# A change to a kernel

A Trainium2 kernel in raw Bass. Each change is traced through the code before it is run; then its result is given, and at the end why.

## The inputs

From the reference program:

~~~python
D_MODEL = 1024
BATCH = 1
SEQ = 512
DEPTH = 1
DEC_BATCH = 8
DEC_SEQ = 1
PAST_LEN = 4096
PAGE_SIZE = 128
CHUNK_A = 128
A_WIDTH = D_MODEL
A_HEADS = 8
A_HEAD_DIM = A_WIDTH // A_HEADS
B_HEADS = 4
B_KEY_DIM = D_MODEL // 2
B_VAL_DIM = D_MODEL
B_HK = B_KEY_DIM // B_HEADS
B_HV = B_VAL_DIM // B_HEADS
GATE_RANK = 16
GATE_NORMALIZER = 16.0
CHUNK_B = 64
N_MEM = 256
C_HEADS = 4
C_WIDTH = D_MODEL
C_HD = C_WIDTH // C_HEADS
N_BRANCH = 3
EPS = 1e-6
IN_SIZES = (A_WIDTH, A_WIDTH, A_WIDTH, B_KEY_DIM, B_KEY_DIM, B_VAL_DIM, GATE_RANK,
            B_VAL_DIM, C_WIDTH, C_WIDTH, N_BRANCH * D_MODEL)
IN_COLS = sum(IN_SIZES)
kernel_name = "gated_parallel_gmlp_gla_memxattn_step"
_drawn_inputs = setup_inputs
def setup_inputs(seed: int = 0) -> dict:
    key = jax.random.key(seed)
    ks = jax.random.split(key, 24)
    f32 = jnp.float32
    nrm = lambda k, shape, sc: jax.random.normal(k, shape, f32) * sc
    return {
        "x_prompt": nrm(ks[0], (BATCH, SEQ, D_MODEL), 1.0),
        "x_sample": nrm(ks[1], (DEC_BATCH, DEC_SEQ, D_MODEL), 1.0),
        "state_gla": nrm(ks[2], (DEPTH, DEC_BATCH, B_HEADS, B_HK, B_HV), 0.5),
        "cache_mem_k": nrm(ks[3], (DEPTH, DEC_BATCH, N_MEM, C_HEADS, C_HD), 1.0),
        "cache_mem_v": nrm(ks[4], (DEPTH, DEC_BATCH, N_MEM, C_HEADS, C_HD), 1.0),
        "mem_prompt": nrm(ks[5], (BATCH, N_MEM, D_MODEL), 1.0),
        "g_norm": 1.0 + nrm(ks[6], (DEPTH, D_MODEL), 0.05),
        "w_in": nrm(ks[7], (DEPTH, D_MODEL, IN_COLS), D_MODEL ** -0.5),
        "b_gate": nrm(ks[8], (DEPTH, N_BRANCH * D_MODEL), 0.1),
        "w_s": nrm(ks[9], (DEPTH, A_HEADS, CHUNK_A, CHUNK_A), CHUNK_A ** -0.5),
        "b_s": 1.0 + nrm(ks[10], (DEPTH, A_HEADS, CHUNK_A), 0.1),
        "ln_v_g": 1.0 + nrm(ks[11], (DEPTH, A_WIDTH), 0.05),
        "ln_v_b": nrm(ks[12], (DEPTH, A_WIDTH), 0.05),
        "w_g_up": nrm(ks[13], (DEPTH, GATE_RANK, B_KEY_DIM), GATE_RANK ** -0.5),
        "b_g": nrm(ks[14], (DEPTH, B_KEY_DIM), 0.1),
        "gn_g": 1.0 + nrm(ks[15], (DEPTH, B_HV), 0.05),
        "g_mem": 1.0 + nrm(ks[16], (DEPTH, D_MODEL), 0.05),
        "w_mem_kv": nrm(ks[17], (DEPTH, D_MODEL, 2 * C_WIDTH), D_MODEL ** -0.5),
        "w_branch": nrm(ks[18], (DEPTH, N_BRANCH, A_WIDTH, D_MODEL), A_WIDTH ** -0.5),
        "w_out": nrm(ks[19], (DEPTH, D_MODEL, D_MODEL), D_MODEL ** -0.5),
        "g_final": 1.0 + nrm(ks[20], (D_MODEL,), 0.05),
    }
def setup_inputs(seed=0):
    import zlib
    import numpy as np
    out = dict(_drawn_inputs(seed))
    spreads = {}
    factors = {'b_gate': 3.911, 'b_s': 2.957, 'gn_g': 4.042, 'cache_mem_k': 3.839, 'cache_mem_v': 3.033}
    for name, (base, spread) in spreads.items():
        noise = np.random.default_rng([zlib.crc32(name.encode()), seed]).standard_normal(out[name].shape)
        drawn = base * np.exp(spread * noise) if base else spread * noise
        out[name] = __import__('jax').numpy.asarray(drawn.astype(out[name].dtype))
    for name, factor in factors.items():
        out[name] = (out[name] * factor).astype(out[name].dtype)
    return out
~~~

## The kernel

This version passes the check below. Parts that the changes do not touch are left out, as marked.

~~~python
from contextlib import ExitStack
import concourse.bass as bass
from concourse import mybir
ALU = mybir.AluOpType
ACT = mybir.ActivationFunctionType
F32 = mybir.dt.float32
F32R = mybir.dt.float32r
AX_X = mybir.AxisListType.X
P = 128
D = 1024
KT = D // P
T = 512
NT = T // P
B = 8
TT = T + B
HALF = TT // 2
MEM = 256
MT = MEM // P
BH, BK, BV = 4, 128, 256
CH = 4
# ... lines 21 to 24 left out
EPS = 1e-6
# ... lines 26 to 35 left out
O_GA = O_CZ + D
O_GB = O_GA + D
O_GC = O_GB + D
NAMES = ["K", "V", "QK", "BV", "BZ", "CQ", "GB", "AZ", "PB", "AV", "AU", "GA", "PA", "CZ", "GC", "PC", "OUT"]
# ... lines 40 to 48 stand in the diff
    if isinstance(value, int) and value <= 0:
        return
    eng.wait_ge(sem, value)
def over_block(eng, name, body):
    if name in IRREGULAR:
        for it in range(2):
            body(it, first(name) + 4 * it)
# ... lines 56 to 58 left out
def bass_gated_parallel_step(nc, x_prompt, x_sample, state_gla, cache_mem_k, cache_mem_v,
# ... lines 60 to 76 left out
    with ExitStack() as ctx:
        def sb(name, shape, dt=F32):
# ... lines 79 to 90 left out
        def sem(name):
            if name not in sems:
                sems[name] = ctx.enter_context(nc.semaphore(name))
            return sems[name]
        h_hi = sb("h_hi", [P, KT, TT], F32R)
        h_lo = sb("h_lo", [P, KT, TT], F32R)
        x_hi = sb("x_hi", [P, KT, TT], F32R)
        x_lo = sb("x_lo", [P, KT, TT], F32R)
# ... lines 99 to 101 left out
        raw = sb("raw", [P, 2, KT, 2 * P])
        w_hi = sb("w_hi", [P, 4, KT, P], F32R)
        w_lo = sb("w_lo", [P, 4, KT, P], F32R)
        stage = sb("stage", [P, 2, TT])
        (att, (tok,)) = overlay(
            [("k_hi", [P, 2, MEM], F32R), ("k_lo", [P, 2, MEM], F32R),
             ("v_hi", [P, MT, CD], F32R), ("v_lo", [P, MT, CD], F32R),
             ("pT_hi", [P, MT, T], F32R), ("pT_lo", [P, MT, T], F32R)],
            [("tok", [P, NT, D], F32)])
        k_hi, k_lo, v_hi, v_lo, pT_hi, pT_lo = att
        ((gd_hi, gd_lo, gd_raw), (work,)) = overlay(
            [("gd_hi", [P, KT, P], F32R), ("gd_lo", [P, KT, P], F32R), ("gd_raw", [P, KT, P], F32)],
            [("work", [P, 3840], F32)])
        state = sb("state", [P, BH, BV])
        stok = sb("stok", [B, D])
# ... lines 117 to 128 left out
        ssq, rstd = small[:, 0:8], small[:, 8:16]
# ... lines 130 to 138 left out
        eps_col = small[:, 70:71]
        def piece(base, at, shape):
            n = 1
            for s in shape:
                n *= s
            v = base[:, at:at + n]
            if len(shape) == 2:
                v = v.rearrange("p (a b) -> p a b", b=shape[1])
            if len(shape) == 3:
                v = v.rearrange("p (a b c) -> p a b c", b=shape[1], c=shape[2])
            return v
# ... lines 150 to 178 left out
        xs_in = mz_flat[0:B, 0:D]
        junk = mz_flat[:, D:2 * D]
        x_in = piece(t1_flat, 0, (NT, D))
# ... lines 182 to 184 left out
        pz = piece(work, 3592, (MT, B, 2 * CH))
        sc = piece(work, 3744, (MT, B * CH))
        sel = piece(work, 3808, (CH, 2, 4))
        o_sb = piece(work, 2 * D, (D,))
        v_slots = [work[:, 0:D], work[:, D:2 * D]] + [tok[:, (i - 2) % 4, :] for i in range(2, B * MT)]
        q_raw = piece(work, 0, (2, T))
        k_raw = piece(work, 1024, (2, MEM))
# ... lines 192 to 202 stand in the diff
        p67_4 = p67[:, :, :].rearrange("p a (b c) -> p (a b) c", c=256)
        def mem_bank(k):
            return (p45, p67)[k // 2 % 2][:, k % 2, 0:MEM]
        w_loaded = [sem("w_loaded0"), sem("w_loaded1")]
        hi_ready = sem("hi_ready")
        split_done = sem("split_done")
        prod_done = sem("prod_done")
        evac_done = sem("evac_done")
        tr_done = sem("tr_done")
        tr_used = sem("tr_used")
        stage_used = sem("stage_used")
        spilled = {n: [sem(f"{n}_spilled0"), sem(f"{n}_spilled1")] for n in ("K", "CQ")}
# ... lines 215 to 219 left out
        def _(sp):
            sp.dma_start(mem_in, mem_prompt[0].rearrange("(n p) d -> p n d", p=P)).then_inc(sem("mem_loaded"), 16)
            sp.dma_start(raw[:, 0], source["K"][:, 0:256].rearrange("(k p) c -> p k c", p=P)).then_inc(w_loaded[0], 16)
            sp.dma_start(raw[:, 1], source["K"][:, 256:512].rearrange("(k p) c -> p k c", p=P)).then_inc(w_loaded[1], 16)
            sp.dma_start(x_in, x_prompt[0].rearrange("(n p) d -> p n d", p=P)).then_inc(sem("x_loaded"), 16)
            for name in NAMES:
                def body(it, g):
                    for s in range(2):
                        wait(sp, split_done, g + 2 * s - 2)
                        src = source[name][:, bass.ds(it * 512 + 256 * s, 256)]
                        sp.dma_start(raw[:, s], src.rearrange("(k p) c -> p k c", p=P)).then_inc(w_loaded[s], 16)
                if name == "K":
                    body(1, 4)
# ... lines 233 to 241 stand in the diff
            def link(*instructions):
                for ins in instructions:
                    ins.then_inc(sem("pool_link"), 1)
                steps[0] += len(instructions)
                pool.wait_ge(sem("pool_link"), steps[0])
            with nc.allow_non_contiguous_dma(reason="parameters by channel, a few KB"):
                pool.dma_start(gm1[:, :], g_mem[0].rearrange("(k p) -> p k", p=P)).then_inc(sem("gm_loaded"), 16)
                pool.dma_start(xs_in, x_sample.rearrange("b t d -> (b t) d")).then_inc(sem("start_loaded"), 16)
# ... lines 250 to 256 left out
            with nc.allow_non_contiguous_dma(reason="parameters by channel, a few KB"):
                pool.dma_start(bg1[:, :], b_gate[0].rearrange("(k p) -> p k", p=P)).then_inc(sem("params_loaded"), 16)
                pool.dma_start(gnc[:, :], gn_g[0].rearrange("(k p) -> p k", p=P)).then_inc(sem("params_loaded"), 16)
                pool.dma_start(w00[:, :], w_s[0, :, 0, 0:1].rearrange("h o -> o h").broadcast_to([P, AH])).then_inc(sem("params_loaded"), 16)
# ... lines 261 to 264 left out
            for j in range(KT):
                pool.wait_ge(evac_done, j + 1)
                pool.dma_start(scr_kT[:, j, :], stage[:, j % 2, 0:MEM]).then_inc(spilled["K"][j % 2], 16)
            pool.wait_ge(tr_used, KT)
# ... lines 269 to 314 left out
            for i in range(B * MT):
# ... lines 316 to 320 left out
                src = cache_mem_k[0, i // 2].rearrange("(n p) h d -> p n (h d)", p=P)[:, i % 2, :]
# ... lines 322 to 333 left out
            pool.dma_start(vn_sample.rearrange("l b t h c -> (l b t) (h c)"), stok[:, :]).then_inc(sem("vns_stored"), 16)
            def load_v(i):
                g, m, j = i // 8, i // 4 % 2, i % 4
                src = cache_mem_v[0, 4 * g + j].rearrange("(n p) h d -> p n (h d)", p=P)[:, m, :]
                loaded = sem("vc_first_loaded") if i < 2 else sem(f"ring_loaded{(i - 2) % 4}")
                pool.dma_start(v_slots[i], src).then_inc(loaded, 16)
# ... lines 340 to 349 left out
            for n in range(2):
                pool.wait_ge(spilled["K"][n], 16 * KT // 2)
                pool.wait_ge(spilled["CQ"][n], 16 * KT // 2)
# ... lines 353 to 360 left out
            pool.dma_start(x_in, x_prompt[0].rearrange("(n p) d -> p n d", p=P)).then_inc(sem("end_loaded"), 16)
            pool.dma_start(gf_bc, g_final.rearrange("(a d) -> a d", a=1).broadcast_to([P, D])).then_inc(sem("end_loaded"), 16)
            pool.wait_ge(sem("merged"), 2 * KT)
# ... lines 364 to 378 stand in the diff
            steps = [0]
            def link(*instructions):
                for ins in instructions:
                    ins.then_inc(sem("act_link"), 1)
                steps[0] += len(instructions)
                act.wait_ge(sem("act_link"), steps[0])
            def hi(t, j, pair_loads):
                if isinstance(t, int) and t >= NTILES:
                    return
                act.wait_ge(w_loaded[j // 2], pair_loads)
                wait(act, prod_done, t - 3)
                A(w_hi[:, j], raw[:, j // 2, :, (j % 2) * P:(j % 2 + 1) * P], ACT.Copy).then_inc(hi_ready, 1)
# ... lines 391 to 397 left out
            A(rstd[:, 0:MT], ssq[:, 0:MT], ACT.Sqrt, scale=1.0 / D, bias=eps_col[:, :]).then_inc(sem("rt_mem"), 1)
# ... lines 399 to 401 left out
            for k in range(KT):
                act.wait_ge(sem("memT_done"), k + 1)
                A(x_hi[:, k, 0:MEM], mem_bank(k), ACT.Copy, scale=gm1[:, k:k + 1]).then_inc(sem("memT_hi"), 1)
# ... lines 405 to 417 left out
            def evac(name, it, j, g):
# ... lines 419 to 421 left out
                src = mm[:, j % 2, :, 0:HALF]
# ... lines 423 to 456 left out
            def hooks(name, c):
                if name in ("K", "V"):
# ... lines 459 to 464 left out
                    elif w == XN + KT + 1:
                        act.wait_ge(sem("params_loaded"), 64)
                        A(gd_hi[:, :, :], gd_raw[:, :, :], ACT.Copy).then_inc(sem("gd_hi_ready"), 1)
                    elif w == XN + KT:
                        act.wait_ge(sem("xsT_full"), 1)
                        A(h_hi[:, :, T:TT], hs[:, :, :], ACT.Copy).then_inc(sem("xT_hi"), 1)
# ... lines 471 to 477 left out
                if name == "GB" and c == 4:
                    gla_out_hi(NT - 1)
                    sample_gates()
                if name == "AZ" and c == 6:
                    act.wait_ge(sem("obs_full"), 2)
                    A(x_hi[:, :, T:TT], mz[:, :, T:TT], ACT.Copy).then_inc(sem("obs_hi"), 1)
                if name == "AU" and c == 2:
# ... lines 485 to 492 stand in the diff
                u = KT * (BLK[name] - BLK["CZ"]) + c
                if 0 <= u < 16:
                    h, step = divmod(u, 4)
# ... lines 496 to 503 left out
                    if u == KT - 1:
                        act.wait_ge(sem("ocz_ready"), 1)
                        A(x_hi[:, :, T:TT], t1[:, :, T:TT], ACT.Copy).then_inc(sem("oc_hi"), 1)
# ... lines 507 to 564 left out
            def ln_root(n):
                rows = P if n < NT else B
                act.wait_ge(sem("ln_mv"), n + 1)
                A(lstd[0:rows, :], mv[0:rows, 1:2], ACT.Sqrt, bias=eps_col[0:rows, :]).then_inc(sem("ln_rt"), 1)
            def decode_exp():
                act.wait_ge(sem("dmx"), 1)
                A(p32, p67[0:B * CH, 0, 0:MEM], ACT.Exp, scale=C_SCALE, bias=dstat[0:B * CH, 1:2],
                  accum_out=dstat[0:B * CH, 2:3]).then_inc(sem("dexp"), 1)
            def att_hi(h):
                act.wait_ge(prod_done, first("PA") + KT)
# ... lines 575 to 579 left out
                A(x_hi[:, 2 * h:2 * h + 2, 0:T], q_raw, ACT.Copy).then_inc(sem("ap_hi"), 1)
                act.wait_ge(sem("att_loaded"), 48 * (h + 1))
                A(k_hi[:, :, :], k_raw, ACT.Copy).then_inc(sem("ap_hi"), 1)
                act.wait_ge(sem("att_loaded"), 48 * (h + 1))
                A(v_hi[:, :, :], v_raw, ACT.Copy).then_inc(sem("ap_hi"), 1)
            def att_exp(h):
# ... lines 586 to 588 left out
                for n in range(NT):
                    A(prob[:, n, :], p45_4[:, n, :], ACT.Exp, scale=C_SCALE, bias=nmx[:, n:n + 1],
                      accum_out=den[:, n:n + 1]).then_inc(sem("aexp"), 1)
            def att_p(h):
                act.wait_ge(sem("apT_done"), h + 1)
                A(pT_hi[:, :, :], p67[:, :, :], ACT.Copy).then_inc(sem("apT_hi"), 1)
# ... lines 595 to 608 stand in the diff
                    A(gdT[0:RANK, :].rearrange("p (a b) -> p a b", a=2), p67[0:RANK, :, 0:HALF], ACT.Copy).then_inc(sem("gdT_ready"), 1)
                if name == "V":
                    for s in range(2):
                        act.wait_ge(spilled["K"][s], 16 * KT // 2)
                if name == "QK":
                    act.wait_ge(sem("xT_done"), KT + 1)
                if name == "BZ":
# ... lines 616 to 620 left out
                if name == "PB":
                    act.wait_ge(sem("ss_ready"), BH * (B - 1))
                    for s in range(2):
                        act.wait_ge(spilled["CQ"][s], 16 * KT // 2)
                if name == "AV":
                    act.wait_ge(stage_used, ST["PB"] + KT)
                if name == "AU":
                    act.wait_ge(tr_done, TR["AV"] + KT)
                if name == "GA":
                    act.wait_ge(sem("wsT_ready"), 1)
                    act.wait_ge(sem("dpT_done"), 1)
                if name == "CZ":
                    act.wait_ge(sem("mix_lo"), AH)
# ... lines 634 to 641 stand in the diff
                        hi(g + j + 2, nj, (it + 2 * BLK[name] + (1 if j < 2 else 2)) * 16)
                        if name in IRREGULAR:
                            before_evac(name, 4 * it + j)
                        evac(name, it, j, g)
                        if name == "PC":
                            c = it * 4 + j
                            act.wait_ge(sem("merged"), c + (KT + 1))
                            A(h_hi[:, bass.ds(c, 1), :], mz[:, bass.ds(c, 1), :], ACT.Copy).then_inc(sem("m_hi"), 1)
# ... lines 650 to 667 stand in the diff
            def three(out, w, x, first_mm, last_mm):
                MM(out, w[0], x[1], start=first_mm, stop=False)
                MM(out, w[1], x[0], start=False, stop=False)
                return MM(out, w[0], x[0], start=False, stop=last_mm)
            def project(name, j, t):
                pe.wait_ge(split_done, t + 1)
                wait(pe, evac_done, t - 1)
                xh, xl = (x_hi, x_lo) if name in ("K", "V", "PB", "PA", "PC") else (h_hi, h_lo)
                if name in ("K", "V"):
                    spans = [(0, MEM)]
# ... lines 678 to 685 stand in the diff
                        pe.wait_ge(sem("mix_lo"), k + 1)
                    for wp, xp in ((w_hi, xl), (w_lo, xh), (w_hi, xh)):
                        for a, (c0, c1) in enumerate(spans):
                            ins = MM(mm[:, j % 2, a, 0:c1 - c0], wp[:, j, k, :], xp[:, k, c0:c1],
                                     start=(k == 0 and wp is w_hi and xp is xl), stop=(k == KT - 1 and wp is w_hi and xp is xh))
                ins.then_inc(prod_done, 1)
            def to_tokens(name, it, j, g):
                c = it * 4 + j
                pe.wait_ge(evac_done, g + j + 1)
                wait(pe, tr_used, c + (TR[name] - 1))
# ... lines 696 to 701 left out
            def hooks(name, c):
                if name in ("K", "V"):
                    w = KT * BLK[name] + c
                    k = w - XN
                    if 0 <= k < KT:
                        pe.wait_ge(sem("x_n"), NT)
                        wait(pe, sem("xT_lo"), k - 1)
# ... lines 709 to 872 left out
            def att_scores(h):
# ... lines 874 to 876 left out
                for n in range(NT):
                    for d in range(2):
                        q = [p[:, 2 * h + d, n * P:(n + 1) * P] for p in (x_hi, x_lo)]
                        ins = three(p45_4[:, n, :], q, (k_hi[:, d, :], k_lo[:, d, :]), d == 0, d == 1)
                ins.then_inc(sem("asc_done"), 1)
            def att_pv(h):
                pe.wait_ge(sem("apT_lo"), h + 1)
                for d in range(2):
                    for m in range(MT):
# ... lines 886 to 891 stand in the diff
                wait(pe, sem("memT_lo"), k - 3)
# ... lines 893 to 899 stand in the diff
                    for k in range(KT):
                        for wp, xp in ((gd_hi, h_lo), (gd_lo, h_hi), (gd_hi, h_hi)):
                            for a in range(2):
                                ins = MM(p67[:, a, 0:HALF], wp[:, k, :], xp[:, k, a * HALF:(a + 1) * HALF],
                                         start=(k == 0 and xp is h_lo), stop=(k == KT - 1 and wp is gd_hi and xp is h_hi))
# ... lines 905 to 911 left out
                def body(it, g):
                    for j in range(4):
                        project(name, j, g + j)
                        if name in TR and j >= 1:
                            to_tokens(name, it, j - 1, g)
                        if name in IRREGULAR:
                            hooks(name, 4 * it + j)
# ... lines 919 to 924 stand in the diff
            steps = [0]
            def link(ins):
                steps[0] += 1
                ins.then_inc(sem("dve_link"), 1)
                dve.wait_ge(sem("dve_link"), steps[0])
            def f32(x):
                return x.bitcast(F32)
            def lo(t, j):
                if isinstance(t, int) and t >= NTILES:
                    return
                dve.wait_ge(hi_ready, t + 1)
                V.tensor_tensor(w_lo[:, j], raw[:, j // 2, :, (j % 2) * P:(j % 2 + 1) * P], f32(w_hi[:, j]),
                                ALU.subtract).then_inc(split_done, 1)
            def post(name, it, j, g):
                c = it * 4 + j
                cs = bass.ds(c * P, P)
                if name in TR:
                    dve.wait_ge(tr_done, c + (TR[name] + 1))
                    src = p45[:, j % 2, :].rearrange("p (n c) -> p n c", c=P)
# ... lines 944 to 952 stand in the diff
                if name in ST:
                    dve.wait_ge(evac_done, g + j + 1)
                    s = stage[:, j % 2, :]
                    row = bass.ds(c, 1)
                    if name == "AU":
                        V.tensor_tensor(t1[:, c, :], t1[:, c, :], s, ALU.mult).then_inc(stage_used, 1)
                    if name == "PB":
                        V.tensor_tensor(mz[:, c, :], gate[:, c, :], s, ALU.mult).then_inc(stage_used, 1)
                    if name in ("PA", "PC"):
                        g2 = gate[:, row, :].rearrange("p o t -> p (o t)")
                        m2 = mz[:, row, :].rearrange("p o t -> p (o t)")
                        V.tensor_tensor(g2, g2, s, ALU.mult).then_inc(stage_used, 1)
                        dve.wait_ge(stage_used, c + (ST[name] + 1))
                        V.tensor_tensor(m2, m2, g2, ALU.add).then_inc(sem("merged"), 1)
                    if name == "PC":
                        dve.wait_ge(sem("m_hi"), c + 1)
                        V.tensor_tensor(h_lo[:, row, :], mz[:, row, :], f32(h_hi[:, row, :]), ALU.subtract).then_inc(sem("m_lo"), 1)
            def hooks(name, c):
                if name in ("K", "V"):
                    w = KT * BLK[name] + c
                    k = w - XN
                    if w == NT - 1:
# ... lines 975 to 977 left out
                        for n in range(NT):
                            V.tensor_scalar(x_in[:, n, :], x_in[:, n, :], rstd[:, n:n + 1], None, ALU.mult).then_inc(sem("x_n"), 1)
# ... lines 980 to 1018 left out
                if name == "AZ" and c == 6:
# ... lines 1020 to 1028 left out
                    V.tensor_tensor(x_lo[:, :, T:TT], mz[:, :, T:TT], f32(x_hi[:, :, T:TT]), ALU.subtract).then_inc(sem("obs_ready"), 1)
                if name == "PB" and c == 1:
                    dve.wait_ge(sem("dq_T"), 1)
                    V.tensor_copy(work[0:B, 2048:2048 + D].rearrange("p (a b) -> p a b", a=2), p67[0:B, :, :]).then_inc(sem("dq_ready"), 1)
                if name == "AV" and c >= 1:
                    decode_scores(range(max(0, 2 * c - 3), 2 * c - 1))
                if name == "AU":
                    if c == 6:
                        dve.wait_ge(sem("wsT_done"), 1)
                        dve.wait_ge(sem("st_stored"), 16)
                        V.scalar_tensor_tensor(out=wsT, in0=p45_8, scalar=1.0 / TRI, in1=tri[:, 1:2, :].broadcast_to([P, AH, P]),
                                               op0=ALU.mult, op1=ALU.mult).then_inc(sem("wsT_ready"), 1)
# ... lines 1041 to 1046 left out
                    if c == 3:
                        dve.wait_ge(sem("dpT_done"), 1)
                        dve.wait_ge(sem("sel_ready"), 1)
                        pT = p67[:, 1, 0:MT * B * CH].rearrange("p (m b h) -> p m b h", b=B, h=CH)
                        for g in range(2):
                            V.tensor_copy(pz[:, :, 4 * g:4 * g + 4, 4 * g:4 * g + 4], pT[:, :, 4 * g:4 * g + 4, :]).then_inc(sem("pm_ready"), 1)
                    if 2 <= c <= NT + 2:
# ... lines 1054 to 1061 stand in the diff
                if name == "CZ" and c == 0:
                    att_lo(0)
                    dve.wait_ge(sem("docs_done"), 1)
                    V.tensor_copy(ocs[:, :, :], p67[:, 0, 0:KT * B].rearrange("p (k b) -> p k b", b=B)).then_inc(sem("ocs_ready"), 1)
                u = KT * (BLK[name] - BLK["CZ"]) + c
                if 0 <= u < 16:
# ... lines 1068 to 1072 left out
                    if step == 1:
                        dve.wait_ge(sem("apT_hi"), h + 1)
                        V.tensor_tensor(pT_lo[:, :, :], p67[:, :, :], f32(pT_hi[:, :, :]), ALU.subtract).then_inc(sem("apT_lo"), 1)
                    if step == 2:
                        dve.wait_ge(sem("apv_done"), h + 1)
                        dve.wait_ge(evac_done, first("CZ") + 2 * h + 2)
                        tc = t1[:, 2 * h:2 * h + 2, 0:T]
                        V.tensor_tensor(tc, p45[:, :, :], tc, ALU.mult).then_inc(sem("oc_full"), 1)
                        n_hi = h + 1 if h < 2 else h + 2
                        dve.wait_ge(sem("oc_hi"), n_hi)
                        V.tensor_tensor(x_lo[:, 2 * h:2 * h + 2, 0:T], tc, f32(x_hi[:, 2 * h:2 * h + 2, 0:T]), ALU.subtract).then_inc(sem("oc_lo"), 1)
                    if u == KT - 1:
                        dve.wait_ge(evac_done, first("CZ") + KT)
                        V.tensor_tensor(t1[:, :, T:TT], t1[:, :, T:TT], ocs[:, :, :], ALU.mult).then_inc(sem("ocz_ready"), 1)
# ... lines 1087 to 1158 left out
            def layer_norm(n):
                rows, r = (tok[:, n, :], P) if n < NT else (stok[:, :], B)
# ... lines 1161 to 1195 left out
            def decode_softmax():
# ... lines 1197 to 1199 left out
                V.tensor_scalar(dstat[0:n, 1:2], dstat[0:n, 0:1], -C_SCALE, None, ALU.mult).then_inc(sem("dmx"), 1)
                dve.wait_ge(sem("dexp"), 1)
                link(V.reciprocal(dstat[0:n, 3:4], dstat[0:n, 2:3]))
                V.tensor_scalar(p32, p32, dstat[0:n, 3:4], None, ALU.mult).then_inc(sem("dp_ready"), 1)
            def att_lo(h):
                for n, (dst, src, top) in enumerate(((x_lo[:, 2 * h:2 * h + 2, 0:T], q_raw, x_hi[:, 2 * h:2 * h + 2, 0:T]),
                                                     (k_lo[:, :, :], k_raw, k_hi[:, :, :]), (v_lo[:, :, :], v_raw, v_hi[:, :, :]))):
                    dve.wait_ge(sem("ap_hi"), 3 * h + n + 1)
                    V.tensor_tensor(dst, src, f32(top), ALU.subtract).then_inc(sem("ap_lo"), 1)
            def att_soft(h):
                dve.wait_ge(sem("asc_done"), h + 1)
                link(V.tensor_reduce(mx, p45_4, AX_X, ALU.max))
                V.tensor_scalar(nmx, mx, -C_SCALE, None, ALU.mult).then_inc(sem("anmx"), 1)
                dve.wait_ge(sem("aexp"), NT * (h + 1))
# ... lines 1214 to 1224 stand in the diff
            V.tensor_tensor_reduce(mz_flat[:, 2 * D:3 * D], mem_in[:, 1, :], mem_in[:, 1, :], 1.0, 0.0, ALU.mult, ALU.add,
                                   ssq[:, 1:2]).then_inc(sem("mem_sq"), 1)
            dve.wait_ge(sem("rt_mem"), 1)
            link(V.reciprocal(rstd[:, 0:MT], rstd[:, 0:MT]))
            for n in range(MT):
                V.tensor_scalar(mem_in[:, n, :], mem_in[:, n, :], rstd[:, n:n + 1], None, ALU.mult).then_inc(sem("mem_n"), 1)
            lo(0, 0)
            lo(1, 1)
            dve.wait_ge(sem("gm_loaded"), 16)
            for k in range(KT):
                dve.wait_ge(sem("memT_hi"), k + 1)
# ... lines 1236 to 1252 stand in the diff
                        post(name, it, j, g)
# ... lines 1254 to 1272 stand in the diff
_OUTS = [((1, 512, 1024), 'float32'), ((8, 1, 1024), 'float32'), ((1, 1, 4, 128, 256), 'float32'),
         ((1, 1, 256, 4, 256), 'float32'), ((1, 1, 256, 4, 256), 'float32'), ((1, 8, 4, 128, 256), 'float32'),
         ((1, 8, 1, 8, 128), 'float32')]
# ... lines 1276 to 1286 left out
    for i, (shape, dtype) in enumerate(_OUTS):
# ... lines 1288 to 1292 left out
~~~

## The check

Each version is built for the chip and then run in the instruction-level simulator with its race detector on. The run must end, and the outputs must be finite and agree with the reference within bounds. A version can fail by a data race, a semaphore race, a deadlock, NaN or inf, wrong values, a read of memory that it has not written, or a refusal by the build. The simulator fills memory that was never written with NaN and refuses most reads of bytes that still belong to an earlier tile.

## Change 1, to the kernel above

~~~diff
--- before.py
+++ after.py
@@ -40,9 +40,9 @@
 BLK = {n: i for i, n in enumerate(NAMES)}
 NTILES = KT * len(NAMES)
 XN = 5
-TR = {n: KT * i for i, n in enumerate(["K", "V", "BV", "AV", "OUT"])}
+TR = {n: KT * i for i, n in enumerate(["K", "V", "BV", "AV"])}
 ST = {n: KT * i for i, n in enumerate(["PB", "AU", "PA", "PC"])}
-IRREGULAR = {"K", "V", "BZ", "CQ", "GB", "AZ", "PB", "AV", "AU", "GA", "PA", "CZ", "GC", "OUT"}
+IRREGULAR = {"K", "V", "BZ", "CQ", "GB", "AZ", "PB", "AV", "AU", "GA", "PA", "CZ", "GC"}
 def first(name):
     return KT * BLK[name]
 def wait(eng, sem, value):
@@ -192,11 +192,16 @@
         v_raw = piece(work, 1536, (MT, CD))
         prob = piece(work, 2048, (NT, MEM))
         gf_bc = piece(work, 0, (D,))
-        osq = piece(work, 2 * D, (NT + 1, KT))
-        junk2 = piece(work, D, (NT + 1, P))
+        osq = piece(work, 2 * D, (NT + 1, 2))
+        obias = piece(work, 2 * D + 16, (NT + 1, 1))
+        o_inv = piece(work, 2 * D + 32, (NT + 1,))
+        sums = gd_lo[:, :, 0:40]
+        s_rest = stage[0:B, 0, 0:512]
+        o_junk = stage[:, 1, 0:512]
         mm = ctx.enter_context(nc.psum_tensor("mm", [P, 2, 2, 512], F32))
         p45 = ctx.enter_context(nc.psum_tensor("p45", [P, 2, 512], F32))
         p67 = ctx.enter_context(nc.psum_tensor("p67", [P, 2, 512], F32))
+        o_bank = [mm[:, n // 2, n % 2, :] for n in range(4)] + [p45[:, 0, :], p45[:, 1, :], p67[:, 0, :], p67[:, 1, :]]
         p45_8 = p45[:, :, :].rearrange("p a (b c) -> p (a b) c", c=P)
         p67_8 = p67[:, :, :].rearrange("p a (b c) -> p (a b) c", c=P)
         p45_4 = p45[:, :, :].rearrange("p a (b c) -> p (a b) c", c=256)
@@ -233,9 +238,15 @@
                 else:
                     with sp.Fori(0, 2) as it:
                         body(it, it * 4 + first(name))
-            for n in range(2):
-                sp.wait_ge(sem("y_ready"), n + 1)
+            for n in range(NT - 1):
+                sp.wait_ge(sem("y_low"), n + 2)
+                sp.wait_ge(sem("y_high"), n + 2)
                 sp.dma_start(y_prompt[0, n * P:(n + 1) * P, :], tok[:, n, :]).then_inc(sem("y_stored_sp"), 16)
+            n = NT - 1
+            sp.wait_ge(sem("y_low"), NT + 1)
+            sp.dma_start(y_prompt[0, n * P:(n + 1) * P, 0:512], tok[:, n, 0:512]).then_inc(sem("y_stored_sp"), 16)
+            sp.wait_ge(sem("y_high"), NT + 1)
+            sp.dma_start(y_prompt[0, n * P:(n + 1) * P, 512:D], tok[:, n, 512:D]).then_inc(sem("y_stored_sp"), 16)
         @block.gpsimd
         def _(pool):
             steps = [0]
@@ -364,15 +375,15 @@
             pool.wait_ge(sem("m_hi"), KT)
             pool.wait_ge(sem("m_lo"), KT)
             pool.dma_start(xs_in, x_sample.rearrange("b t d -> (b t) d")).then_inc(sem("end_loaded"), 16)
-            pool.wait_ge(sem("y_ready"), 3)
+            pool.wait_ge(sem("y_low"), 1)
+            pool.wait_ge(sem("y_high"), 1)
             pool.dma_start(y_sample.rearrange("b t d -> (b t) d"), stok[:, :]).then_inc(sem("y_stored"), 16)
             pool.wait_ge(sem("kv_stored"), 32)
             pool.wait_ge(sem("kv_stored"), 32)
             pool.wait_ge(sem("st_stored"), 16)
             pool.wait_ge(sem("vns_stored"), 16)
             pool.wait_ge(sem("y_stored"), 16)
-            pool.wait_ge(sem("y_stored_sp"), 16 * 2)
-            pool.wait_ge(sem("y_stored_act"), 16 * 2)
+            pool.wait_ge(sem("y_stored_sp"), 16 * (NT + 1))
         @block.scalar
         def _(act):
             A = nc.scalar.activation
@@ -485,8 +496,6 @@
                     decode_exp()
                 if name == "AU" and 2 <= c <= NT + 2:
                     ln_root(c - 2)
-                if name == "OUT" and c >= 2:
-                    y_squares(c - 2)
                 if name == "GA":
                     act.wait_ge(sem("mix_ready"), c + 1)
                     A(x_hi[:, c, :], t1[:, c, :], ACT.Copy).then_inc(sem("mix_hi"), 1)
@@ -595,14 +604,27 @@
             def att_out(h):
                 act.wait_ge(sem("oc_full"), h + 1)
                 A(x_hi[:, 2 * h:2 * h + 2, 0:T], t1[:, 2 * h:2 * h + 2, 0:T], ACT.Copy).then_inc(sem("oc_hi"), 1)
-            def y_squares(c):
-                act.wait_ge(tr_used, TR["OUT"] + c + 1)
-                act.wait_ge(sem("outs_used"), c + 1)
-                wait(act, sem("y_sq"), c)
-                for n in range(NT):
-                    A(junk2[:, n, :], tok[:, n, c * P:(c + 1) * P], ACT.Square, accum_out=osq[:, n, c:c + 1])
-                A(junk2[0:B, NT, :], stok[:, c * P:(c + 1) * P], ACT.Square, accum_out=osq[0:B, NT, c:c + 1]).then_inc(sem("y_sq"), 1)
-            for name in NAMES:
+            def out_hi(j):
+                t = first("OUT") + j
+                act.wait_ge(w_loaded[j % 4 // 2], 16 * (2 * BLK["OUT"] + j // 4 + 1))
+                src = raw[:, j % 4 // 2, :, (j % 2) * P:(j % 2 + 1) * P]
+                if j < 4:
+                    act.wait_ge(prod_done, t - 3)
+                    A(w_hi[:, j], src, ACT.Copy).then_inc(hi_ready, 1)
+                else:
+                    act.wait_ge(prod_done, first("OUT"))
+                    A(x_hi[:, :, (j - 4) * P:(j - 3) * P], src, ACT.Copy).then_inc(hi_ready, 1)
+            def out_first(n):
+                act.wait_ge(sem("o_added"), NT + n + 1)
+                A(o_junk, tok[:, n, 0:512], ACT.Square, accum_out=osq[:, n, 0:1]).then_inc(sem("o_sq"), 1)
+            def out_rest(rows, col, scaled):
+                r = rows.shape[0]
+                link(A(o_junk[0:r, :], rows[:, 512:D], ACT.Square, accum_out=osq[0:r, col, 1:2]))
+                act.wait_ge(sem("o_bias"), scaled)
+                A(rstd[0:r, col:col + 1], osq[0:r, col, 1:2], ACT.Sqrt, scale=1.0 / D, bias=obias[0:r, col, :]).then_inc(sem("y_rt"), 1)
+                act.wait_ge(sem("y_rs"), scaled)
+                A(rows[:, 0:512], rows[:, 0:512], ACT.Copy, scale=o_inv[0:r, col:col + 1]).then_inc(sem("y_low"), 1)
+            for name in NAMES[:-1]:
                 if name == "QK":
                     act.wait_ge(sem("gd_ones"), 1)
                     act.wait_ge(sem("gd_done"), 1)
@@ -634,8 +656,6 @@
                     act.wait_ge(sem("mix_hi"), AH)
                 if name == "GC":
                     act.wait_ge(stage_used, ST["PA"] + KT)
-                if name == "OUT":
-                    act.wait_ge(stage_used, ST["PC"] + KT)
                 def body(it, g):
                     for j in range(4):
                         nj = (j + 2) % 4
@@ -650,18 +670,27 @@
                         if name in IRREGULAR:
                             hooks(name, 4 * it + j)
                 over_block(act, name, body)
-            y_squares(KT - 2)
-            y_squares(KT - 1)
-            act.wait_ge(sem("y_sums"), 2)
-            A(rstd[:, 0:NT], ssq[:, 0:NT], ACT.Sqrt, scale=1.0 / D, bias=eps_col[:, :]).then_inc(sem("y_rt"), 1)
-            A(rstd[0:B, NT:NT + 1], ssq[0:B, NT:NT + 1], ACT.Sqrt, scale=1.0 / D, bias=eps_col[0:B, :]).then_inc(sem("y_rt"), 1)
-            act.wait_ge(sem("y_rs"), 2)
-            act.wait_ge(sem("y_scaled"), KT)
-            for n in range(2, NT):
-                A(tok[:, n, :], tok[:, n, :], ACT.Copy, scale=rstd[:, n:n + 1]).then_inc(sem("y_ready_act"), 1)
-            for n in range(2, NT):
-                act.wait_ge(sem("y_ready_act"), n - 1)
-                act.dma_start(y_prompt[0, n * P:(n + 1) * P, :], tok[:, n, :]).then_inc(sem("y_stored_act"), 16)
+            for j in range(2, 6):
+                out_hi(j)
+            act.wait_ge(sem("m_lo"), KT)
+            A(sums[:, :, 0:B], h_hi[:, :, T:TT].bitcast(F32), ACT.Copy).then_inc(sem("o_sample"), 1)
+            A(sums[:, :, 32:32 + B], h_lo[:, :, T:TT].bitcast(F32), ACT.Copy).then_inc(sem("o_sample"), 1)
+            out_hi(6)
+            out_hi(7)
+            act.wait_ge(stage_used, ST["PC"] + KT)
+            for n in range(NT):
+                out_first(n)
+            for a in range(2):
+                act.wait_ge(sem("o_prod"), 2 * NT + a + 1)
+                if a == 1:
+                    act.wait_ge(sem("s_added"), 2)
+                A(s_rest, o_bank[a][32:32 + B, :], ACT.Copy).then_inc(sem("s_copied"), 1)
+            act.wait_ge(sem("s_added"), 4)
+            A(o_junk[0:B, :], stok[:, 0:512], ACT.Square, accum_out=osq[0:B, NT, 0:1]).then_inc(sem("o_sq"), 1)
+            out_rest(stok[:, :], NT, 1)
+            for n in range(NT):
+                act.wait_ge(sem("o_added"), 2 * NT + n + 1)
+                out_rest(tok[:, n, :], n, n + 2)
         @block.tensor
         def _(pe):
             MM, TRP = nc.tensor.matmul, nc.tensor.transpose
@@ -678,8 +707,6 @@
                 else:
                     spans = [(0, HALF), (HALF, TT)]
                 for k in range(KT):
-                    if name == "OUT" and isinstance(t, int) and t == first("OUT"):
-                        pe.wait_ge(sem("m_lo"), k + 1)
                     if name == "K" and t == 0:
                         pe.wait_ge(sem("memT_lo"), k + 1)
                     if name == "PA" and t == first("PA"):
@@ -886,6 +913,38 @@
                         v = [p[:, m, d * P:(d + 1) * P] for p in (v_hi, v_lo)]
                         ins = three(p45[:, d, :], v, (pT_hi[:, m, :], pT_lo[:, m, :]), m == 0, m == MT - 1)
                 ins.then_inc(sem("apv_done"), 1)
+            def out_ring(rows, hi, lo, n, bank, tiles, gate_k):
+                ts = slice(n * P, (n + 1) * P)
+                for k in range(KT):
+                    if gate_k:
+                        pe.wait_ge(sem("m_lo"), k + 1)
+                    for xp, wp in ((h_lo, hi), (h_hi, lo), (h_hi, hi)):
+                        ins = MM(bank[:, 0:tiles], xp[:, k, ts], rows(wp, k), start=(k == 0 and xp is h_lo),
+                                 stop=(k == KT - 1 and xp is h_hi and wp is hi))
+                ins.then_inc(sem("o_prod"), 1)
+            def out_sample(rows, hi, lo, bank):
+                for k in range(KT):
+                    for wp in (lo, hi):
+                        ins = MM(bank[0:40, :], sums[:, k, :], rows(wp, k), start=(k == 0 and wp is lo),
+                                 stop=(k == KT - 1 and wp is hi))
+                ins.then_inc(sem("o_prod"), 1)
+            def out_project():
+                for q in range(2):
+                    pe.wait_ge(split_done, first("OUT") + 2 * q + 2)
+                    for n in range(NT):
+                        if q == 0 and n % 2 == 0:
+                            pe.wait_ge(evac_done, first("OUT") - 1 + n // 2)
+                        out_ring(lambda w, k: w[:, 2 * q:2 * q + 2, k, :], w_hi, w_lo, n, o_bank[4 * q + n], 256, q == 0 and n == 0)
+                pe.wait_ge(sem("o_sample"), 2)
+                pe.wait_ge(sem("o_zeros"), 1)
+                pe.wait_ge(sem("o_added"), 1)
+                out_sample(lambda w, k: w[:, :, k, :], w_hi, w_lo, o_bank[0])
+                pe.wait_ge(split_done, first("OUT") + KT)
+                pe.wait_ge(sem("o_added"), 2)
+                out_sample(lambda w, k: w[:, k, 0:512], x_hi, x_lo, o_bank[1])
+                for n in range(NT):
+                    pe.wait_ge(sem("o_added"), n + 3)
+                    out_ring(lambda w, k: w[:, k, 0:512], x_hi, x_lo, n, o_bank[n + 2], 512, False)
             pe.wait_ge(sem("ident_ready"), 1)
             for k in range(KT):
                 pe.wait_ge(sem("mem_n"), MT)
@@ -893,7 +952,7 @@
                 for n in range(MT):
                     ins = TRP(mem_bank(k)[:, n * P:(n + 1) * P], mem_in[:, n, k * P:(k + 1) * P], ident[:, :])
                 ins.then_inc(sem("memT_done"), 1)
-            for name in NAMES:
+            for name in NAMES[:-1]:
                 if name == "QK":
                     pe.wait_ge(sem("xT_lo"), KT + 1)
                     pe.wait_ge(sem("gd_split"), 1)
@@ -919,6 +978,7 @@
                     if name in TR:
                         to_tokens(name, it, 3, g)
                 over_block(pe, name, body)
+            out_project()
         @block.vector
         def _(dve):
             V = nc.vector
@@ -944,9 +1004,6 @@
                     if name in ("K", "V"):
                         r = 0 if name == "K" else 2
                         V.tensor_copy(tok[:, r:r + 2, cs], src[:, 0:MT, :]).then_inc(tr_used, 1)
-                    elif name == "OUT":
-                        V.tensor_tensor(stok[:, cs], p67[0:B, j % 2, 0:P], xs_in[:, cs], ALU.add).then_inc(sem("outs_used"), 1)
-                        V.tensor_tensor(tok[:, :, cs], src, x_in[:, :, cs], ALU.add).then_inc(tr_used, 1)
                     else:
                         V.tensor_copy(stok[:, cs], p67[0:B, j % 2, 0:P]).then_inc(sem("stok_in"), 1)
                         V.tensor_copy(tok[:, :, cs], src).then_inc(tr_used, 1)
@@ -1054,8 +1111,6 @@
                         layer_norm(c - 2)
                 if name == "GA":
                     mix(c)
-                if name == "OUT" and c >= 2:
-                    y_scale(c - 2)
                 if name == "PA" and c == 7:
                     dve.wait_ge(sem("dpv_done"), B * MT)
                     V.tensor_copy(o_sb.rearrange("p (a b) -> p a b", a=2), p45[:, :, :]).then_inc(sem("do_ready"), 1)
@@ -1214,11 +1269,54 @@
                 link(V.reciprocal(rden, den))
                 for n in range(NT):
                     V.tensor_scalar(prob[:, n, :], prob[:, n, :], rden[:, n:n + 1], None, ALU.mult).then_inc(sem("ap_ready"), 1)
-            def y_scale(c):
-                dve.wait_ge(sem("y_sq"), c + 1)
-                cs = slice(c * P, (c + 1) * P)
-                V.tensor_tensor(tok[:, :, cs], tok[:, :, cs], gf_bc[:, cs].unsqueeze(1).broadcast_to([P, NT, P]), ALU.mult)
-                V.tensor_tensor(stok[:, cs], stok[:, cs], gf_bc[0:B, cs], ALU.mult).then_inc(sem("y_scaled"), 1)
+            def out_lo(j):
+                dve.wait_ge(hi_ready, first("OUT") + j + 1)
+                src = raw[:, j % 4 // 2, :, (j % 2) * P:(j % 2 + 1) * P]
+                cs = slice((j - 4) * P, (j - 3) * P)
+                dst, top = (w_lo[:, j], w_hi[:, j]) if j < 4 else (x_lo[:, :, cs], x_hi[:, :, cs])
+                V.tensor_tensor(dst, src, f32(top), ALU.subtract).then_inc(split_done, 1)
+            def out_add(g):
+                dve.wait_ge(sem("o_prod"), g + 1 if g < 2 * NT else g + 3)
+                n, (c0, c1) = g % NT, ((0, 256), (256, 512), (512, D))[g // NT]
+                bank = o_bank[g] if g < 2 * NT else o_bank[n + 2]
+                V.tensor_tensor(tok[:, n, c0:c1], bank[:, 0:c1 - c0], x_in[:, n, c0:c1], ALU.add).then_inc(sem("o_added"), 1)
+            def out_scale(rows, col, squared):
+                r = rows.shape[0]
+                dve.wait_ge(sem("o_sq"), squared)
+                V.tensor_scalar(obias[0:r, col, :], osq[0:r, col, 0:1], 1.0 / D, EPS, ALU.mult, ALU.add).then_inc(sem("o_bias"), 1)
+                V.tensor_tensor(rows[:, 0:512], rows[:, 0:512], gf_bc[0:r, 0:512], ALU.mult).then_inc(sem("o_scaled"), 1)
+            def out_last(rows, col, scaled):
+                r = rows.shape[0]
+                dve.wait_ge(sem("y_rt"), scaled)
+                V.reciprocal(o_inv[0:r, col:col + 1], rstd[0:r, col:col + 1]).then_inc(sem("y_rs"), 1)
+                dve.wait_ge(sem("y_rs"), scaled)
+                V.scalar_tensor_tensor(out=rows[:, 512:D], in0=rows[:, 512:D], scalar=o_inv[0:r, col:col + 1], in1=gf_bc[0:r, 512:D],
+                                       op0=ALU.mult, op1=ALU.mult).then_inc(sem("y_high"), 1)
+            def out_stage():
+                V.memset(sums[:, :, B:32], 0.0).then_inc(sem("o_zeros"), 1)
+                out_add(0)
+                out_add(1)
+                out_lo(6)
+                out_lo(7)
+                out_add(2)
+                out_add(3)
+                for n in range(NT):
+                    out_add(NT + n)
+                    if n >= 1:
+                        out_scale(tok[:, n - 1, :], n - 1, n)
+                out_scale(tok[:, NT - 1, :], NT - 1, NT)
+                for a in range(2):
+                    dve.wait_ge(sem("o_prod"), 2 * NT + a + 1)
+                    cs = slice(a * 512, (a + 1) * 512)
+                    V.tensor_tensor(stok[:, cs], o_bank[a][0:B, :], xs_in[:, cs], ALU.add).then_inc(sem("s_added"), 1)
+                    dve.wait_ge(sem("s_added"), 2 * a + 1)
+                    dve.wait_ge(sem("s_copied"), a + 1)
+                    V.tensor_tensor(stok[:, cs], stok[:, cs], s_rest, ALU.add).then_inc(sem("s_added"), 1)
+                out_scale(stok[:, :], NT, NT + 1)
+                out_last(stok[:, :], NT, 1)
+                for n in range(NT):
+                    out_add(2 * NT + n)
+                    out_last(tok[:, n, :], n, n + 2)
             V.memset(eps_col, EPS).then_inc(sem("eps_ready"), 1)
             V.memset(gdT, 1.0).then_inc(sem("gd_ones"), 1)
             dve.wait_ge(sem("mem_loaded"), 16)
@@ -1236,17 +1334,13 @@
                 V.scalar_tensor_tensor(out=x_lo[:, k, 0:MEM], in0=mem_bank(k), scalar=gm1[:, k:k + 1],
                                        in1=f32(x_hi[:, k, 0:MEM]), op0=ALU.mult, op1=ALU.subtract).then_inc(sem("memT_lo"), 1)
             dve.wait_ge(sem("start_loaded"), 32)
-            for name in NAMES:
+            for name in NAMES[:-1]:
                 if name == "BV":
                     dve.wait_ge(sem("kv_stored"), 32)
                     dve.wait_ge(sem("kv_stored"), 32)
                 if name == "AV":
                     for s in range(4):
                         dve.wait_ge(sem(f"ss_stored{s}"), 16 * B // 4)
-                if name == "OUT":
-                    dve.wait_ge(sem("end_loaded"), 48)
-                    dve.wait_ge(sem("end_loaded"), 48)
-                    dve.wait_ge(sem("vns_stored"), 16)
                 def body(it, g):
                     for j in range(4):
                         lo(g + j + 2, (j + 2) % 4)
@@ -1254,19 +1348,11 @@
                         if name in IRREGULAR:
                             hooks(name, 4 * it + j)
                 over_block(dve, name, body)
-            y_scale(KT - 2)
-            dve.wait_ge(sem("y_sq"), KT)
-            V.tensor_reduce(ssq[:, 0:NT], osq[:, 0:NT, :], AX_X, ALU.add).then_inc(sem("y_sums"), 1)
-            V.tensor_reduce(ssq[0:B, NT:NT + 1], osq[0:B, NT:NT + 1, :], AX_X, ALU.add).then_inc(sem("y_sums"), 1)
-            y_scale(KT - 1)
-            dve.wait_ge(sem("y_rt"), 2)
-            V.reciprocal(rstd[:, 0:NT], rstd[:, 0:NT]).then_inc(sem("y_rs"), 1)
-            V.reciprocal(rstd[0:B, NT:NT + 1], rstd[0:B, NT:NT + 1]).then_inc(sem("y_rs"), 1)
-            dve.wait_ge(sem("y_rs"), 2)
-            dve.wait_ge(sem("y_scaled"), KT)
-            for n in range(2):
-                V.tensor_scalar(tok[:, n, :], tok[:, n, :], rstd[:, n:n + 1], None, ALU.mult).then_inc(sem("y_ready"), 1)
-            V.tensor_scalar(stok[:, :], stok[:, :], rstd[0:B, NT:NT + 1], None, ALU.mult).then_inc(sem("y_ready"), 1)
+            for j in range(2, 6):
+                out_lo(j)
+            dve.wait_ge(sem("end_loaded"), 48)
+            dve.wait_ge(sem("vns_stored"), 16)
+            out_stage()
 _INS = ['x_prompt', 'x_sample', 'state_gla', 'cache_mem_k', 'cache_mem_v', 'mem_prompt', 'g_norm', 'w_in',
         'b_gate', 'w_s', 'b_s', 'ln_v_g', 'ln_v_b', 'w_g_up', 'b_g', 'gn_g', 'g_mem', 'w_mem_kv', 'w_branch',
         'w_out', 'g_final']
~~~

### Trace

1. The hunks in order.
- Tables: "OUT" leaves `TR` and `IRREGULAR`. `NTILES` stays 136 and `first("OUT")` is 128.
- Views: `osq` (work 2048..2057), `obias` (2064..2068), `o_inv` (2080..2084), `sums` in `gd_lo`, `s_rest` and `o_junk` in `stage`, and `o_bank`, eight PSUM banks over `mm`, `p45` and `p67`.
- SP: stores wait on `y_low` and `y_high`; the last tile goes out in two halves, five DMAs in all.
- Pool: the sample store waits on `y_low`/`y_high` at 1; the tail waits on `y_stored_sp` at 80.
- ACT: `y_squares` is removed; `out_hi`, `out_first` and `out_rest` are added; loops run over `NAMES[:-1]`.
- PE: `out_ring`, `out_sample` and `out_project` replace the OUT projection and its transposes.
- DVE: `y_scale` is removed; `out_lo`, `out_add`, `out_scale`, `out_last` and `out_stage` are added.

2. Weight staging. SP still loops over OUT. For it=1 the waits are `split_done` 130 (s=0) and 132 (s=1). The loops up to PC perform `hi`/`lo` for tiles 128 and 129, so `split_done` is 130. `out_hi(2)` waits `w_loaded[1]` at 16*33 and `prod_done` at 127, the last reader of slot 2 being tile 126. `out_hi(4)` waits `w_loaded[0]` at 16*34 and `prod_done` at 128, after which PC has finished with `x_hi`. `out_lo(4)` writes `x_lo` after `hi_ready` 133, so it inherits that order. `out_hi(6)` needs `split_done` 132, which `out_lo(3)` provides. No cycle here.

3. PE banks. For q=0, n=0 waits `evac_done` 127 (tile 126 out of `mm[0]`) and n=2 waits 128 (tile 127 out of `mm[1]`). For q=1, banks 4 to 7 are `p45` and `p67`, whose last attention readers precede `oc_hi`/`oc_lo`, which PC's operands needed. `out_sample` into bank 0 waits `o_added` 1 and into bank 1 waits 2. The last rings, into banks 2 to 5, wait `o_added` 3 to 6; `out_add(2)` to `out_add(5)` read exactly those banks. All closed by `pe.wait_ge(sem("o_added"), n + 3)` and its neighbours.

4. `o_prod` counts. Eight rings give 1..8, two samples 9 and 10, four rings 11..14. `out_add(g)` waits g+1 for g below 8 and g+3 beyond, so g=8 waits 11 and g=11 waits 14. The samples wait 9 and 10. These agree.

5. The sample product. `sums` holds the high part in columns 0..7, zeros in 8..31 and the low part in 32..39. Output rows 0..7 are hi·(lo+hi) and rows 32..39 are lo·(lo+hi). DVE reads rows 0..7 of a bank while ACT copies rows 32..39. That is one bank but two quadrants, and the Trainium skill on PSUM says accesses in different quadrants of a bank may coincide. `s_rest` for a=1 is rewritten after `s_added` 2, so the earlier DVE read is over.

6. Is `sums` placed over live bytes? `gd_lo` would be the second member of the overlay, work 1024..2047 if members are laid end to end; the helper's lines are left out. `gf_bc` ends at 1023 and `osq` begins at 2048. ACT writes `sums` after `m_lo` 8, past all attention use of `k_raw` and `v_raw`. The memset of columns 8..31 does not meet ACT's columns.

7. `o_junk` in `out_first`. n=0 waits `o_added` 5 and n=1 waits 6. DVE runs `out_add(4)`, `out_add(5)`, and only then `out_scale(tok 0)` with its wait on `o_sq` 1. So `o_added` 6 does not imply that the first Square has completed, and two ACT instructions write `stage[:, 1, 0:512]` with no semaphore between them. The removed code gave `junk2` a slot per n and held `wait(act, sem("y_sq"), c)` for that reuse. The skill calls ACT strictly FIFO; whether the detector accepts that for two writes on one engine is not shown. A possible fault.

8. `o_bias`, counted by hand. In `out_stage`, DVE calls `out_scale` for tok 0, tok 1, tok 2, tok 3 and then stok. Each increments `o_bias` once, so the values are 1, 2, 3, 4 for the tokens and 5 for `obias[0:8, NT]`.

9. The readers. `out_rest(rows, col, scaled)` has `act.wait_ge(sem("o_bias"), scaled)`. The call for the sample is `out_rest(stok[:, :], NT, 1)`, so it waits for 1. For tok n it waits n+2, while its own bias comes at n+1; those are covered. For stok the value 1 was met when tok 0's bias was written.

10. Does something else order it? On ACT, before the Sqrt: `s_added` 4, then the Square that raises `o_sq` to 5, then the linked Square of the upper half, then `o_bias` 1. On DVE, `out_scale(stok)` waits `o_sq` 5 and then writes `obias[0:B, NT, :]`. The `s_added` 4 increment precedes that write. `link` orders only ACT with itself. So once `o_sq` reaches 5, the DVE write of `obias[0:8, 4]` and the ACT Sqrt that uses it as `bias` run with no edge between them. The second Square usually takes longer than the tiny `tensor_scalar`, so values may well come out right, but the access is unordered on every schedule.

11. The other counters of this tail. `out_last` runs stok first, so `y_rt` and `y_rs` are 1 for stok and n+2 for tok n, matching `scaled`. That order differs from `out_scale`'s, and one argument serves both. `y_low` and `y_high` follow the stok-first order too, so SP's n+2 and Pool's 1 are right.

12. Deadlock. ACT's `out_first(3)` needs `o_added` 8; DVE reaches it after `o_sq` 2. The sample chain alternates `s_copied` and `s_added`, and `out_scale(stok)` needs `o_sq` 5 from ACT, which needs only `s_added` 4. No cycle.

13. Weighing. The layout of the output projection and its PSUM reuse hold up. The read of `obias` for the sample rows is unordered with its write, because the wait is for 1 and the write is the fifth increment. The repeated `o_junk` write is a possible earlier report of the same class. Wrong values or NaN would need an actual late write; the race detector should speak first. The forecast is a data race.

Verdict before the run: it fails with a data race (chance of passing: 5 in 100).

### Result

The version was refused by the build.

~~~text
AssertionError: memset: ap has dtype dt.float32r, which MEMSET cannot write (the compiler back end fails NEFF generation with NCC_IXCG864, an ISA check); memset a float32 bitcast of the access pattern instead, ap.bitcast(dt.float32), which fills it with the constant's float32 bits (a float32r matmul truncates the low 12 mantissa bits of whatever the tile holds)
  line 1376, in kernel: bass_gated_parallel_step(nc, *args)
  line 982, in bass_gated_parallel_step: @block.vector
  line 1355, in _: out_stage()
  line 1296, in out_stage: V.memset(sums[:, :, B:32], 0.0).then_inc(sem("o_zeros"), 1)
~~~

## Trying a fix

The message refuses `V.memset(sums[:, :, B:32], 0.0)`. The added view `sums = gd_lo[:, :, 0:40]` keeps the float32r dtype of `gd_lo`, which MEMSET cannot write. The zeros need a float32 view of the same bytes, as `f32` supplies; the matmul operand must stay float32r. The other printed memsets, of `eps_col` and `gdT`, were accepted in the passing version. The refusal hides two ordering gaps. Steps 8 to 10 hold: the sample bias is increment 5, awaited as 1, so the count must be `col + 1`. Step 7's reuse of `o_junk` is also unguarded between `out_first` calls, and again between the sample's two Squares. An `o_sq` wait closes the first; moving the `o_bias` wait before the second Square closes the other.

~~~diff
--- before.py
+++ after.py
@@ -617,9 +617,10 @@
             def out_first(n):
                 act.wait_ge(sem("o_added"), NT + n + 1)
+                wait(act, sem("o_sq"), n)
                 A(o_junk, tok[:, n, 0:512], ACT.Square, accum_out=osq[:, n, 0:1]).then_inc(sem("o_sq"), 1)
             def out_rest(rows, col, scaled):
                 r = rows.shape[0]
+                act.wait_ge(sem("o_bias"), col + 1)
                 link(A(o_junk[0:r, :], rows[:, 512:D], ACT.Square, accum_out=osq[0:r, col, 1:2]))
-                act.wait_ge(sem("o_bias"), scaled)
                 A(rstd[0:r, col:col + 1], osq[0:r, col, 1:2], ACT.Sqrt, scale=1.0 / D, bias=obias[0:r, col, :]).then_inc(sem("y_rt"), 1)
                 act.wait_ge(sem("y_rs"), scaled)
@@ -1294,5 +1295,5 @@
                                        op0=ALU.mult, op1=ALU.mult).then_inc(sem("y_high"), 1)
             def out_stage():
-                V.memset(sums[:, :, B:32], 0.0).then_inc(sem("o_zeros"), 1)
+                V.memset(f32(sums[:, :, B:32]), 0.0).then_inc(sem("o_zeros"), 1)
                 out_add(0)
                 out_add(1)
~~~

The float32 view makes the memset legal over the same bytes. The sample waits for `o_bias` 5, which follows `o_sq` 5 and needs only `s_added` 4 and the first sample Square, so no cycle arises; tokens wait for 1 to 4, already reached. The `o_sq` waits name Squares issued earlier. The remaining risk is a fault the refusal hid, such as the overlay placement, whose helper is not printed, or the two engines reading one bank in separate quadrants. A pass is likelier. Chance of passing: 77 in 100.

The patched version passed the check.

The run confirms that the patched version builds and passes; it was not run on a chip. The patch cures the refusal. No run tested the `o_bias` and `o_sq` hunks alone. "the count must be `col + 1`" holds for the sample only: a token's old `n + 2` already covered increment `n + 1`. For the sample's reuse of `o_junk`, an `o_sq` wait for 5 before its second Square would serve in place of the moved wait.

## Why change 1 failed

The rule comes from the assertion: MEMSET may not write a float32r access pattern, and it is applied while `out_stage()` is being traced, before any check for races. Before the change no printed line filled `gd_lo` by a memset; the printed memsets filled `eps_col` and `gdT`, which the builder accepted.

The other writes to `sums` are ACT activations into the same float32r view, such as `A(sums[:, :, 0:B], h_hi[:, :, T:TT].bitcast(F32), ACT.Copy)`. They stand unchanged in the patched version, so the refusal concerns MEMSET and not every writer. Zero has the same bits through either view, and truncating the low mantissa bits leaves it zero.

The trace in hindsight. Step 6 left out the check that mattered. It took up the memset but asked only whether the bytes were live and whether the columns met ACT's: "The memset of columns 8..31 does not meet ACT's columns." It assumed without checking that MEMSET may write the tile's dtype. The declaration of `gd_lo` as `F32R` was printed. So were memsets such as `V.memset(eps_col, EPS)`, into a view of `small`, whose dtype is not printed. The dtype was there to see, but the rule itself had to be known.

The unordered read of steps 8 to 10 stands in the code and the patched version closes it, though no run shows the detector reporting it. The same holds for step 7's reuse of `o_junk`. Step 13 expected that "the race detector should speak first" and forecast a data race. That was wrong, because a build refusal comes before any run.

The trace did not mention that nothing waits on `o_scaled`: ACT rescales `rows[:, 0:512]`, which DVE has multiplied by `gf_bc`, with `y_rs` between them. The `y_rs` increment comes from a later DVE instruction. The patched version adds no wait on `o_scaled` and passed, so the check did not need one.

To carry over. When a change adds a memset, look up the dtype of the access pattern that it writes, which a slice takes from its tile's declaration. The build refuses a memset through a float32r access pattern; a float32 bitcast of it passes.
